# A change to a kernel

A Trainium2 kernel in Tile for eight cores. Each change is traced through the code before it is run; then its result is given, and at the end why.

## The inputs

From the reference program:

~~~python
D_MODEL = 2048
BATCH = 1
SEQ = 256
DEPTH = 2
GRID_W = 64
N_MIXERS = 2
HEAD_DIM = 128
A_HEADS = 16
A_KV_HEADS = 4
ROPE_THETA = 10000.0
A_Q_BLOCK = 128
A_QKV_WIDTH = (A_HEADS + 2 * A_KV_HEADS) * HEAD_DIM
B_GROUPS = ((128, 1), (512, 4), (2048, 16))
B_HEADS_PER_GROUP = 8
B_Q_BLOCK = 64
B_WIDTH = len(B_GROUPS) * B_HEADS_PER_GROUP * HEAD_DIM
B_QKV_WIDTH = 3 * B_WIDTH
REL_BUCKETS = 32
REL_MAX_DISTANCE = 1024
D_FF = 5632
CONV_WIDTH = 3
EPS = 1e-6
NEG_INF = -1e30
N_A_LAYERS = (DEPTH + 1) // 2
N_B_LAYERS = DEPTH // 2
kernel_name = "hybrid_axial_gqa_dilated_convffn_encoder"
_drawn_inputs = setup_float32
def setup_float32(seed: int = 0) -> dict:
    key = jax.random.key(0)
    ks = jax.random.split(key, 16)
    f32 = jnp.float32
    nrm = lambda k, shape, sc: jax.random.normal(k, shape, f32) * sc
    return {
        "x": jax.random.normal(ks[0], (BATCH, SEQ, D_MODEL), f32),
        "a_w_qkv": nrm(ks[1], (N_A_LAYERS, D_MODEL, A_QKV_WIDTH), D_MODEL ** -0.5),
        "a_w_o": nrm(ks[2], (N_A_LAYERS, A_HEADS * HEAD_DIM, D_MODEL), (A_HEADS * HEAD_DIM) ** -0.5),
        "a_q_gain": 1.0 + nrm(ks[3], (N_A_LAYERS, HEAD_DIM), 0.02),
        "a_k_gain": 1.0 + nrm(ks[4], (N_A_LAYERS, HEAD_DIM), 0.02),
        "b_w_qkv": nrm(ks[5], (N_B_LAYERS, D_MODEL, B_QKV_WIDTH), D_MODEL ** -0.5),
        "b_w_o": nrm(ks[6], (N_B_LAYERS, B_WIDTH, D_MODEL), B_WIDTH ** -0.5),
        "rel_bias": nrm(ks[7], (REL_BUCKETS, len(B_GROUPS) * B_HEADS_PER_GROUP), 0.5),
        "mix_norm": 1.0 + nrm(ks[8], (DEPTH, D_MODEL), 0.02),
        "ffn_norm": 1.0 + nrm(ks[9], (DEPTH, D_MODEL), 0.02),
        "w_up": nrm(ks[10], (DEPTH, D_MODEL, 2 * D_FF), D_MODEL ** -0.5),
        "conv_w": nrm(ks[11], (DEPTH, CONV_WIDTH, 2 * D_FF), CONV_WIDTH ** -0.5),
        "conv_b": nrm(ks[12], (DEPTH, 2 * D_FF), 0.01),
        "w_down": nrm(ks[13], (DEPTH, D_FF, D_MODEL), D_FF ** -0.5),
        "final_norm": 1.0 + nrm(ks[14], (D_MODEL,), 0.02),
    }
def setup_float32(seed=0):
    import zlib
    import numpy as np
    out = dict(_drawn_inputs(seed))
    spreads = {}
    factors = {'a_q_gain': 8.0,
     'a_k_gain': 8.0,
     'mix_norm': 8.0,
     'conv_b': 5.507,
     'final_norm': 21.625,
     'ffn_norm': 4.929,
     'rel_bias': 3.565}
    for name, (base, spread) in spreads.items():
        noise = np.random.default_rng([zlib.crc32(name.encode()), seed]).standard_normal(out[name].shape)
        drawn = base * np.exp(spread * noise) if base else spread * noise
        out[name] = __import__('jax').numpy.asarray(drawn.astype(out[name].dtype))
    for name, factor in factors.items():
        out[name] = (out[name] * factor).astype(out[name].dtype)
    return out
def setup_inputs():
    return {k: jnp.asarray(v).astype(jnp.bfloat16) for k, v in setup_float32(0).items()}
~~~

## The kernel

This version passes the check below.

~~~python
import math
import ml_dtypes
import numpy as np
import concourse.bass as bass
from concourse import mybir
BF = mybir.dt.bfloat16
F32 = mybir.dt.float32
F16 = mybir.dt.float16
I32 = mybir.dt.int32
ALU = mybir.AluOpType
ACTF = mybir.ActivationFunctionType
AX = mybir.AxisListType
G8 = [list(range(8))]
ALL = ("core_a", "core_b", "hbm")
EPS = 1e-6
SCALE = 128 ** -0.5
NEG = -1e30
FF = 704
def input_shard_spec():
    return {
        "a_w_o": (None, None, ALL),
        "b_w_o": (None, None, ALL),
        "w_down": (None, ALL, None),
        "ffn_norm": (None, ALL),
        "final_norm": (ALL,),
    }
def _bf(a):
    return np.ascontiguousarray(np.asarray(a, np.float32).astype(ml_dtypes.bfloat16))
def _bucket(rel):
    nb, max_exact = 16, 8
    base = np.where(rel > 0, nb, 0)
    n = np.abs(rel)
    nf = np.maximum(n, 1).astype(np.float32)
    large = max_exact + (
        np.log(nf / np.float32(max_exact)) / np.float32(math.log(1024 / max_exact)) * np.float32(nb - max_exact)
    ).astype(np.int32)
    large = np.minimum(large, nb - 1)
    return base + np.where(n < max_exact, n, large)
def _rope_tables():
    pos = np.arange(256)
    inv = (10000.0 ** (-np.arange(32, dtype=np.float64) / 32)).astype(np.float32)
    rows = (pos // 64).astype(np.float32)[:, None] * inv[None]
    cols = (pos % 64).astype(np.float32)[:, None] * inv[None]
    t = [np.cos(rows), np.cos(cols), -np.sin(rows), -np.sin(cols), np.sin(rows), np.sin(cols)]
    return np.stack(t, axis=1).astype(np.float32)
def kernel(tc, ins, outs):
    nc = tc.nc
    out = outs[0]
    pid = nc.sync.partition_id()
    ident_np = np.eye(128)
    c_ident = nc.inline_tensor(_bf(np.stack([ident_np, ident_np[::-1]], axis=1)), name="c_ident")
    c_identf = nc.inline_tensor(ident_np.astype(np.float32), name="c_identf")
    c_rope = nc.inline_tensor(np.ascontiguousarray(_rope_tables().reshape(2, 128, 6, 32).transpose(1, 0, 2, 3)), name="c_rope")
    delta = np.arange(511) - 255
    oh = np.zeros((32, 512), np.float32)
    oh[_bucket(delta), np.arange(511)] = 1.0
    c_oh = nc.inline_tensor(_bf(oh), name="c_oh")
    mk = np.full((24, 512), NEG, np.float32)
    for g, dil in enumerate((1, 4, 16)):
        ok = (np.abs(delta) <= 64 * dil) & (delta % dil == 0)
        mk[g * 8:(g + 1) * 8, :511][:, ok] = 0.0
    c_mask = nc.inline_tensor(mk, name="c_mask")
    with tc.sbuf_pool(name="const", bufs=1) as cp, tc.sbuf_pool(name="wts", bufs=1) as wp, \
            tc.sbuf_pool(name="big", bufs=1) as bp, tc.sbuf_pool(name="work", bufs=2) as kp, \
            tc.psum_pool(name="ps", bufs=8) as pp, \
            tc.tile_pool(name="dr", bufs=1, space=bass.MemoryType.DRAM) as dp:
        def bank(shape=(128, 512), dt=F32, name="bk"):
            return pp.tile(list(shape), dt, name=name, tag="bk")
        chain = []
        def after(inst, on, why):
            tc.add_manual_dep(inst.ins, on.ins.name, mybir.DependencyInfo(mybir.DependencyClass.Sync, mybir.DependencyReason.DATA), reason=why)
        def load(out_, in_):
            d = nc.sync.dma_start(out=out_, in_=in_)
            if len(chain) >= 3:
                after(d, chain[-3], "pace")
            chain.append(d)
            return d
        ordered = tc.manual_schedule(engines={mybir.EngineType.PE, mybir.EngineType.DVE, mybir.EngineType.Activation, mybir.EngineType.SP})
        ordered.__enter__()
        x_sb = [bp.tile([128, 2048], BF, name=f"x_sb{t}", tag=("A", "A2")[t]) for t in range(2)]
        ident = cp.tile([128, 2, 128], BF, name="ident")
        idb = ident[:, 0, :]
        flip = ident[:, 1, :]
        grow0 = cp.tile([16, 128], BF, name="grow0")
        grow = cp.tile([8, 128], BF, name="grow")
        rope = bp.tile([128, 2, 6, 32], F32, name="rope", tag="oy0")
        gqk = cp.tile([128, 2, 128], BF, name="gqk")
        nc.sync.dma_start(out=x_sb[0][:], in_=ins["x"][0, 0:128, :])
        nc.scalar.dma_start(out=ident[:], in_=c_ident[:, :, :])
        nc.scalar.dma_start(out=grow0[:], in_=ins["mix_norm"][0, :].rearrange("(k p) -> k p", p=128))
        nc.scalar.dma_start(out=gqk[:, 0, :], in_=ins["a_q_gain"][0, :].partition_broadcast(128))
        nc.scalar.dma_start(out=gqk[:, 1, :], in_=ins["a_k_gain"][0, :].partition_broadcast(128))
        nc.scalar.dma_start(out=rope[:], in_=c_rope[:, :, :, :])
        wqa = wp.tile([128, 16, 512], BF, name="wqa", tag="wqa")
        aq = ins["a_w_qkv"]
        kv = pid // 2
        for c in range(4):
            rows = slice(c * 512, (c + 1) * 512)
            ks = slice(c * 4, (c + 1) * 4)
            nc.sync.dma_start(out=wqa[:, ks, 0:256], in_=aq[0, rows, bass.ds(pid * 256, 256)].rearrange("(k p) c -> p k c", p=128))
            nc.sync.dma_start(out=wqa[:, ks, 256:384], in_=aq[0, rows, bass.ds(kv * 128 + 2048, 128)].rearrange("(k p) c -> p k c", p=128))
            nc.sync.dma_start(out=wqa[:, ks, 384:512], in_=aq[0, rows, bass.ds(kv * 128 + 2560, 128)].rearrange("(k p) c -> p k c", p=128))
            if c == 0:
                nc.sync.dma_start(out=x_sb[1][:], in_=ins["x"][0, 128:256, :])
        def small(out_, in_):
            nc.sync.dma_start(out=out_, in_=in_)
        identf = cp.tile([128, 128], F32, name="identf")
        small(identf[:], c_identf[:, :])
        xres = cp.tile([128, 2, 256], BF, name="xres")
        small(xres[:], ins["x"][0, :, bass.ds(pid * 256, 256)].rearrange("(t p) c -> p t c", p=128))
        small(grow[0:4, :], ins["ffn_norm"][:, :].rearrange("l (k p) -> (l k) p", p=128))
        small(grow[4:6, :], ins["mix_norm"][1, bass.ds(pid * 256, 256)].rearrange("(k p) -> k p", p=128))
        small(grow[6:8, :], ins["final_norm"][:].rearrange("(k p) -> k p", p=128))
        onesf = cp.tile([128, 128], F32, name="onesf")
        nc.vector.memset(onesf[:], 1.0)
        oneb = cp.tile([128, 1], BF, name="oneb")
        nc.vector.memset(oneb[:], 1.0)
        nhalf = cp.tile([128, 4], F32, name="nhalf")
        nc.vector.memset(nhalf[:], -0.5)
        dummy = cp.tile([128, 1], F32, name="dummy")
        def preload(func):
            nc.scalar.activation(dummy[:], nhalf[:, 0:1], func)
        idh = cp.tile([128, 128], F16, name="idh")
        nc.vector.tensor_copy(idh[:], idb)
        ssx = cp.tile([128, 2], F32, name="ssx")
        junk = bp.tile([128, 2048], BF, name="junk", tag="hx0")
        xT = [bp.tile([128, 16, 128], BF, name=f"xT{t}", tag=("B", "B2")[t]) for t in range(2)]
        wqs = wqa[:].bitcast(F16)
        gTa = cp.tile([128, 16], F32, name="gTa")
        pq = [bank(), bank()]
        def x_in(t):
            nc.scalar.activation(junk[:], x_sb[t][:], ACTF.Square, accum_out=ssx[:, t:t + 1])
            for gk in range(2):
                pt = bank([128, 8, 128], BF)
                for k in range(8):
                    kb = gk * 8 + k
                    nc.tensor.transpose(pt[:, k, :], x_sb[t][:, kb * 128:(kb + 1) * 128], idb)
                nc.vector.tensor_copy(xT[t][:, gk * 8:(gk + 1) * 8, :], pt[:])
        def qkv_mm(c, t):
            for kb in range(c * 4, c * 4 + 4):
                nc.tensor.matmul(pq[t][:], xT[t][:, kb, :], wqs[:, kb, :], start=kb == 0, stop=kb == 15)
        def fold(c):
            for kb in range(c * 4, c * 4 + 4):
                nc.vector.tensor_scalar(wqs[:, kb, :], wqa[:, kb, :], gTa[:, kb:kb + 1], None, ALU.mult)
        preload(ACTF.Exp)
        x_in(0)
        pg = bank([128, 16], BF)
        nc.tensor.transpose(pg[:], grow0[:], idb[0:16, 0:16])
        nc.vector.tensor_copy(gTa[:], pg[:])
        fold(0)
        qkv_mm(0, 0)
        x_in(1)
        qkv_mm(0, 1)
        cg = bp.tile([128, 2, 3, 128], F32, name="cg", tag="act")
        sg = bp.tile([128, 2, 3, 128], F32, name="sg", tag="qkT")
        for t in range(2):
            for hh in range(3):
                gi = gqk[:, 0 if hh < 2 else 1, :].rearrange("p (a b c) -> p a b c", a=2, b=2)
                cv_ = cg[:, t, hh, :].rearrange("p (a b c) -> p a b c", a=2, b=2)
                sv_ = sg[:, t, hh, :].rearrange("p (a b c) -> p a b c", a=2, b=2)
                for b in range(2):
                    nc.gpsimd.tensor_tensor(cv_[:, :, b, :], rope[:, t, 0:2, :], gi[:, :, b, :], ALU.mult)
                    nc.gpsimd.tensor_tensor(sv_[:, :, b, :], rope[:, t, 2 + 2 * b:4 + 2 * b, :], gi[:, :, 1 - b, :], ALU.mult)
        rstd = cp.tile([128, 2], F32, name="rstd")
        rstd2 = cp.tile([128, 2], F32, name="rstd2")
        fold(1)
        for t in range(2):
            qkv_mm(1, t)
        nc.vector.tensor_scalar(rstd[:], ssx[:], 1.0 / 2048, EPS, ALU.mult, ALU.add)
        nc.vector.reciprocal(rstd2[:], rstd[:])
        nc.vector.tensor_scalar(rstd2[:], rstd2[:], 1.0 / 128, None, ALU.mult)
        nc.gpsimd.tensor_tensor(rstd[:], rstd[:], nhalf[:, 0:2], ALU.pow)
        for c in range(2, 4):
            fold(c)
            for t in range(2):
                qkv_mm(c, t)
        woa = [bp.tile([128, 8, 256], BF, name=f"woa{i}", tag=("A", "A2")[i]) for i in range(2)]
        crow = cp.tile([88, 128], BF, name="crow")
        cw = ins["conv_w"].rearrange("l t n -> (l t) n")
        cb = ins["conv_b"]
        aux = bp.tile([32, 2048], BF, name="aux", tag="B")
        oh_sb = aux[:, 0:512]
        ln = aux[0:24, 512:1024]
        mask_sb = aux[0:24, 1024:2048].bitcast(F32)
        rb = cp.tile([32, 24], BF, name="rb")
        smalls = []
        for gv in range(2):
            for lt in range(6):
                smalls.append((crow[gv * 30 + lt * 5:gv * 30 + lt * 5 + 5, :], cw[lt, bass.ds(pid * FF + gv * 5632, 640)].rearrange("(c p) -> c p", p=128)))
            smalls.append((crow[60:66, gv * 64:(gv + 1) * 64], cw[:, bass.ds(pid * FF + gv * 5632 + 640, 64)]))
            for l in range(2):
                smalls.append((crow[66 + gv * 10 + l * 5:71 + gv * 10 + l * 5, :], cb[l, bass.ds(pid * FF + gv * 5632, 640)].rearrange("(c p) -> c p", p=128)))
            smalls.append((crow[86:88, gv * 64:(gv + 1) * 64], cb[:, bass.ds(pid * FF + gv * 5632 + 640, 64)]))
        smalls += [(oh_sb, c_oh[:, :]), (mask_sb, c_mask[:, :]), (rb[:], ins["rel_bias"][:, :])]
        def some_small(n):
            for _ in range(min(n, len(smalls))):
                small(*smalls.pop(0))
        def load_up(l):
            w = wp.tile([128, 16, 2 * FF], BF, name=f"wup{l}", tag="wup")
            w5 = wp.tile([128, 16, 128], BF, name=f"w5{l}", tag="w5")
            for r in range(8):
                for gv in range(2):
                    load(w[:, r * 2:(r + 1) * 2, gv * FF:(gv + 1) * FF],
                         ins["w_up"][l, r * 256:(r + 1) * 256, bass.ds(pid * FF + gv * 5632, FF)].rearrange("(k p) c -> p k c", p=128))
                    some_small(1)
            return w, w5
        def load_down(l):
            w = wp.tile([128, 6, 2048], BF, name=f"wdn{l}", tag="wdn")
            for c in range(5):
                for h in range(2):
                    load(w[:, c, h * 1024:(h + 1) * 1024], ins["w_down"][l, c * 128:(c + 1) * 128, h * 1024:(h + 1) * 1024])
            load(w[0:64, 5, :], ins["w_down"][l, 640:704, :])
            return w
        for i in range(2):
            for h in range(2):
                load(woa[i][:, h * 4:h * 4 + 4], ins["a_w_o"][0, i * 1024 + h * 512:i * 1024 + h * 512 + 512].rearrange("(k p) c -> p k c", p=128))
                some_small(2)
        wup0 = load_up(0)
        some_small(99)
        qT = bp.tile([128, 3, 256], F32, name="qTa", tag="qTa")
        va = cp.tile([128, 2, 128], F16, name="va")
        cs = cp.tile([128, 2, 3], F32, name="cs")
        scq = cp.tile([128, 2, 2], F32, name="scq")
        nscq = cp.tile([128, 2, 2], F32, name="nscq")
        rq = []
        for t in range(2):
            qk = pq[t][:, 0:384]
            ssh = kp.tile([128, 3], F32, name="ssh")
            for hh in (2, 0, 1):
                nc.scalar.activation(junk[:, hh * 128:(hh + 1) * 128], pq[t][:, hh * 128:(hh + 1) * 128], ACTF.Square, accum_out=ssh[:, hh:hh + 1])
            t1 = kp.tile([128, 3, 128], F32, name="t1", tag="wa")
            nc.vector.tensor_tensor(t1[:], qk.rearrange("p (h d) -> p h d", h=3), cg[:, t], ALU.mult)
            t2 = kp.tile([128, 3, 128], F32, name="t2", tag="wb")
            t2v = t2[:].rearrange("p h (a b c) -> p (h a) b c", a=2, b=2)
            qkv_ = qk.rearrange("p (x b c) -> p x b c", x=6, b=2)
            sgv = sg[:, t].rearrange("p h (a b c) -> p (h a) b c", a=2, b=2)
            for b in range(2):
                nc.vector.tensor_tensor(t2v[:, :, b, :], qkv_[:, :, 1 - b, :], sgv[:, :, b, :], ALU.mult)
            nc.vector.tensor_tensor(t1[:], t1[:], t2[:], ALU.add)
            nc.vector.tensor_scalar(cs[:, t], ssh[:], rstd2[:, t:t + 1], EPS, ALU.mult, ALU.add)
            nc.gpsimd.tensor_tensor(cs[:, t], cs[:, t], nhalf[:, 0:3], ALU.pow)
            rq.append(t1)
        ptq = [bank([128, 3, 128], F32) for _ in range(2)]
        for t in range(2):
            for hh in range(2):
                nc.tensor.transpose(ptq[t][:, hh, :], rq[t][:, hh, :], identf[:])
            nc.scalar.copy(qT[:, 0:2, t * 128:(t + 1) * 128], ptq[t][:, 0:2])
        for t in range(2):
            kk = kp.tile([128, 128], F32, name="kk", tag="dg")
            nc.vector.tensor_scalar(kk[:], rq[t][:, 2, :], cs[:, t, 2:3], rstd[:, t:t + 1], ALU.mult, ALU.mult)
            nc.tensor.transpose(ptq[t][:, 2, :], kk[:], identf[:])
        for t in range(2):
            nc.vector.tensor_scalar(scq[:, t], cs[:, t, 0:2], rstd[:, t:t + 1], SCALE, ALU.mult, ALU.mult)
            nc.scalar.copy(qT[:, 2, t * 128:(t + 1) * 128], ptq[t][:, 2])
        nc.vector.tensor_scalar(nscq[:], scq[:], -1.0, None, ALU.mult)
        for t in range(2):
            nc.scalar.activation(va[:, t, :], pq[t][:, 384:512], ACTF.Copy, scale=rstd[:, t:t + 1])
        def allgather(dst, src, stream):
            with tc.collective(replica_groups=G8, shared_outs=[dst], sems=1, stream=stream) as cc:
                (recv,) = cc.sems
                inc = cc.remote_dma_broadcast_einops(dst, src, remote_sem=recv, repeat="R p f -> S p R f")
                cc.wait_inc(recv, inc, acquire=[dst])
        def alltoall(dst, src, stream):
            with tc.collective(replica_groups=G8, shared_outs=[dst], sems=1, stream=stream) as cc:
                (recv,) = cc.sems
                inc = cc.remote_dma_broadcast_einops(dst, src, remote_sem=recv, rearrange="R p (S f) -> S p R f")
                cc.wait_inc(recv, inc, acquire=[dst])
        psc = [[bank([128, 256], F32) for _ in range(2)] for _ in range(2)]
        pA = [kp.tile([128, 2, 256], F16, name="pA", tag="wa") for _ in range(2)]
        mxA = cp.tile([128, 2, 2], F32, name="mxA")
        lsA = cp.tile([128, 2, 2], F32, name="lsA")
        pTA = [kp.tile([128, 2, 2, 128], F16, name="pT", tag="wb") for _ in range(2)]
        def a_max(t, hh):
            m = mxA[:, t, hh:hh + 1]
            nc.vector.tensor_reduce(m, psc[t][hh][:], AX.X, ALU.max)
            nc.vector.tensor_tensor(m, m, nscq[:, t, hh:hh + 1], ALU.mult)
            nc.scalar.activation(pA[t][:, hh, :], psc[t][hh][:], ACTF.Exp, bias=m, scale=scq[:, t, hh:hh + 1], accum_out=lsA[:, t, hh:hh + 1])
        def a_norm(t, hh):
            nc.vector.reciprocal(lsA[:, t, hh:hh + 1], lsA[:, t, hh:hh + 1])
            nc.vector.tensor_scalar(pA[t][:, hh, :], pA[t][:, hh, :], lsA[:, t, hh:hh + 1], None, ALU.mult)
        oall = [None, None]
        def a_tail(t):
            pt = bank([128, 2, 2, 128], F16)
            for kb in range(2):
                for hh in range(2):
                    nc.tensor.transpose(pt[:, kb, hh, :], pA[t][:, hh, kb * 128:(kb + 1) * 128], idh[:])
            nc.vector.tensor_copy(pTA[t][:, 0], pt[:, 0])
            nc.scalar.copy(pTA[t][:, 1], pt[:, 1])
            po = bank([128, 256], F32)
            for kb in range(2):
                nc.tensor.matmul(po[:], va[:, kb, :], pTA[t][:, kb].rearrange("p h q -> p (h q)"), start=kb == 0, stop=kb == 1)
            osend = kp.tile([128, 256], F16, name="osend", tag="wc")
            nc.vector.tensor_copy(osend[:], po[:])
            orecv = bp.tile([128, 8, 256], F16, name=f"oall{t}", tag=f"oy{t}")
            allgather(orecv[:], osend[:], f"s{t}")
            oall[t] = orecv
        for t in range(2):
            for hh in range(2):
                nc.tensor.matmul(psc[t][hh][:], qT[:, hh, t * 128:(t + 1) * 128], qT[:, 2, :], start=True, stop=True)
        a_max(0, 0)
        a_max(0, 1)
        a_norm(0, 0)
        a_max(1, 0)
        a_norm(0, 1)
        a_max(1, 1)
        a_tail(0)
        a_norm(1, 0)
        a_norm(1, 1)
        a_tail(1)
        preload(ACTF.Silu)
        stok = cp.tile([128, 2], F32, name="stok")
        sinv = cp.tile([128, 2], F32, name="sinv")
        sbc = cp.tile([128, 256], F32, name="sbc")
        nc.vector.tensor_scalar(stok[:].bitcast(I32), rstd[:].bitcast(I32), 0x7F800000, None, ALU.bitwise_and)
        nc.vector.reciprocal(sinv[:], stok[:])
        for t in range(2):
            dg0 = kp.tile([128, 128], F32, name="dg")
            nc.vector.tensor_scalar(dg0[:], identf[:], stok[:, t:t + 1], None, ALU.mult)
            pb0 = bank([128, 128], F32)
            nc.tensor.matmul(pb0[:], onesf[:], dg0[:], start=True, stop=True)
            nc.scalar.copy(sbc[:, t * 128:(t + 1) * 128], pb0[:])
        hres = cp.tile([128, 2, 256], F32, name="hres")
        for t in range(2):
            pr = bank([128, 2, 128], BF)
            for j in range(2):
                nc.tensor.transpose(pr[:, j, :], xres[:, t, j * 128:(j + 1) * 128], idb)
            nc.vector.tensor_copy(hres[:, :, t * 128:(t + 1) * 128], pr[:])
        gT = cp.tile([128, 8], F32, name="gT")
        pg = bank([128, 8], BF)
        nc.tensor.transpose(pg[:], grow[:], idb[0:8, 0:8])
        nc.vector.tensor_copy(gT[:], pg[:])
        def wo_mm(w, xall, nper, t, kb_of):
            ph = [bank([128, 128], F32) for _ in range(2)]
            for j in range(2):
                n = 0
                for r in range(8):
                    for m in range(nper):
                        nc.tensor.matmul(ph[j][:], w(kb_of(r, m))[:, j * 128:(j + 1) * 128], xall[:, r, m * 128:(m + 1) * 128],
                                         start=n == 0, stop=n == 8 * nper - 1)
                        n += 1
            return ph
        def wo_stage(w, xall, nper, t, kb_of, gain_col, stream, hd):
            ph = wo_mm(w, xall, nper, t, kb_of)
            msg = kp.tile([128, 258], F16, name="msg", tag="msgj0")
            sq = kp.tile([128, 2, 128], BF, name="sq", tag="sqj0")
            ts = slice(t * 128, (t + 1) * 128)
            for j in range(2):
                nc.vector.tensor_tensor(hres[:, j, ts], ph[j][:], hres[:, j, ts], ALU.add)
                nc.scalar.activation(sq[:, j, :], hres[:, j, ts], ACTF.Square)
                nc.vector.scalar_tensor_tensor(msg[:, j * 128:(j + 1) * 128], hres[:, j, ts], gT[:, gain_col + j:gain_col + j + 1], sbc[:, ts], ALU.mult, ALU.mult)
            pss = bank([128, 1], F32)
            for j in range(2):
                nc.tensor.matmul(pss[:], sq[:, j, :], oneb[:], start=j == 0, stop=j == 1)
            nc.scalar.copy(msg[:, 256:258].bitcast(F32), pss[:])
            recv = bp.tile([128, 8, 258], F16, name=f"hx{t}", tag=f"hx{t}")
            allgather(recv[:].bitcast(F32), msg[:].bitcast(F32), stream)
            hd.append(recv)
        def rstd_row(recv_ssq, dst_row, t):
            nc.vector.tensor_reduce(dst_row, recv_ssq, AX.X, ALU.add)
            nc.vector.tensor_scalar(dst_row, dst_row, 1.0 / 2048, EPS, ALU.mult, ALU.add)
            nc.gpsimd.tensor_tensor(dst_row, dst_row, nhalf[:, 0:1], ALU.pow)
            nc.vector.tensor_tensor(dst_row, dst_row, sinv[:, t:t + 1], ALU.mult)
        def rstd_diag(dst_row):
            dg = kp.tile([128, 128], F32, name="dg")
            nc.vector.tensor_scalar(dg[:], identf[:], dst_row, None, ALU.mult)
            return dg
        def rstd_bc(dg, dst_col):
            pb = bank([128, 128], F32)
            nc.tensor.matmul(pb[:], onesf[:], dg[:], start=True, stop=True)
            nc.scalar.copy(dst_col, pb[:])
        def ssq_view(recv, off):
            return recv[:, :, off:off + 2].bitcast(F32).rearrange("p r o -> p (r o)")
        def up_stage(l, hx, w):
            rrow = kp.tile([128, 2], F32, name="rrow")
            rbc = kp.tile([128, 256], F32, name="rbc")
            pu = [bank([128, 2, 256], F32) for _ in range(6)]
            def lhs(i, gv, kb):
                if i < 5:
                    return w[0][:, kb, gv * FF + i * 128:gv * FF + (i + 1) * 128]
                return w[1][:, kb, :]
            act = bp.tile([128, 6, 256], F16, name=f"act{l}", tag="act")
            nc.gpsimd.memset(act[64:128, 5, :], 0.0)
            rstd_row(ssq_view(hx[0], 256), rrow[:, 0:1], 0)
            dgs = [rstd_diag(rrow[:, 0:1])]
            for r in range(8):
                for gv in range(2):
                    nc.vector.tensor_copy(w[1][:, 2 * r:2 * r + 2, gv * 64:(gv + 1) * 64], w[0][:, 2 * r:2 * r + 2, gv * FF + 640:gv * FF + 704])
                for i in range(6):
                    for gv in range(2 if i < 5 else 1):
                        for j in range(2):
                            nc.tensor.matmul(pu[i][:, gv, 0:128], lhs(i, gv, 2 * r + j), hx[0][:, r, j * 128:(j + 1) * 128],
                                             start=r == 0 and j == 0 and gv == 0, stop=r == 7 and j == 1, skip_group_check=True)
            rstd_bc(dgs[0], rbc[:, 0:128])
            rstd_row(ssq_view(hx[1], 256), rrow[:, 1:2], 1)
            dgs.append(rstd_diag(rrow[:, 1:2]))
            order = (5, 0, 1, 2, 3, 4)
            st = {}
            def wcol(i, gv, tap):
                if i < 5:
                    col = gv * 30 + l * 15 + tap * 5 + i if tap < 3 else 66 + gv * 10 + l * 5 + i
                else:
                    col = 60 + l * 3 + tap if tap < 3 else 86 + l
                return cvT[:, col:col + 1]
            def conv1(i):
                for gv in range(2 if i < 5 else 1):
                    us = kp.tile([128, 256], F32, name=f"us{gv}")
                    nc.vector.tensor_tensor(us[:], pu[i][:, gv, :], rbc[:], ALU.mult)
                    c = kp.tile([128, 256], F32, name=f"cv{gv}", bufs=3)
                    nc.scalar.activation(c[:], us[:], ACTF.Identity, bias=wcol(i, gv, 3), scale=wcol(i, gv, 1))
                    d = None
                    if i in (0, 1, 2, 3):
                        d = kp.tile([128, 256], F32, name=f"cd{gv}", tag=("wa", "wb")[gv])
                        nc.scalar.activation(d[:], us[:], ACTF.Identity, scale=wcol(i, gv, 2))
                    st[i, gv] = (us, c, d)
            def conv2(i):
                for gv in range(2 if i < 5 else 1):
                    us, c, d = st[i, gv]
                    nc.vector.scalar_tensor_tensor(c[:, 1:256], us[:, 0:255], wcol(i, gv, 0), c[:, 1:256], ALU.mult, ALU.add)
                    if d is not None:
                        nc.gpsimd.tensor_tensor(c[:, 0:255], c[:, 0:255], d[:, 1:256], ALU.add)
                    else:
                        nc.vector.scalar_tensor_tensor(c[:, 0:255], us[:, 1:256], wcol(i, gv, 2), c[:, 0:255], ALU.mult, ALU.add)
            def glu(i):
                c = st[i, 0][1]
                if i < 5:
                    nc.scalar.activation(c[:], c[:], ACTF.Silu)
                    nc.vector.tensor_tensor(act[:, i, :], c[:], st[i, 1][1][:], ALU.mult)
                else:
                    vl = kp.tile([128, 256], F32, name="vl", tag="us1")
                    nc.scalar.activation(c[0:64, :], c[0:64, :], ACTF.Silu)
                    nc.scalar.copy(vl[0:64, :], c[64:128, :])
                    nc.vector.tensor_tensor(act[0:64, 5, :], c[0:64, :], vl[0:64, :], ALU.mult)
            for n, i in enumerate(order):
                for gv in range(2 if i < 5 else 1):
                    for r in range(8):
                        for j in range(2):
                            nc.tensor.matmul(pu[i][:, gv, 128:256], lhs(i, gv, 2 * r + j), hx[1][:, r, j * 128:(j + 1) * 128],
                                             start=False, stop=r == 7 and j == 1, skip_group_check=True)
                    if n == 0 and gv == 0:
                        rstd_bc(dgs[1], rbc[:, 128:256])
                conv1(i)
                if n > 0:
                    conv2(order[n - 1])
                if n > 1:
                    glu(order[n - 2])
            conv2(order[5])
            glu(order[4])
            glu(order[5])
            return act
        def down_mm(j, act, w, pd, cs_):
            for c in cs_:
                for s_ in range(8):
                    nc.tensor.matmul(pd[s_ // 2][:, s_ % 2, :], w[:, c, s_ * 256 + j * 128:s_ * 256 + (j + 1) * 128], act[:, c, :],
                                     start=c == 5 and s_ % 2 == 0, stop=c == 4, skip_group_check=True)
        def down_send(l, j, pd):
            snd = bp.tile([128, 8, 256], F16, name=f"snd{l}{j}", tag="B" if j == 0 else "B2")
            for s2 in range(4):
                if s2 % 2 == 0:
                    nc.scalar.copy(snd[:, 2 * s2:2 * s2 + 2, :], pd[s2][:])
                else:
                    nc.vector.tensor_copy(snd[:, 2 * s2:2 * s2 + 2, :], pd[s2][:])
            rcv = bp.tile([128, 8, 256], F16, name=f"rcv{l}{j}", tag="A" if j == 0 else "A2")
            alltoall(rcv[:], snd[:].rearrange("p s f -> p (s f)"), f"s{j}")
            return rcv
        def down_reduce(j, rcv, gain_col):
            pr = bank([128, 256], F32)
            for r in range(8):
                nc.tensor.matmul(pr[:], idh[:], rcv[:, r, :], start=r == 0, stop=r == 7)
            nc.vector.tensor_tensor(hres[:, j, :], pr[:], hres[:, j, :], ALU.add)
            msg = kp.tile([128, 260], F16, name=f"msgj{j}")
            sq = kp.tile([128, 256], BF, name=f"sqj{j}")
            nc.scalar.activation(sq[:], hres[:, j, :], ACTF.Square)
            nc.vector.scalar_tensor_tensor(msg[:, 0:256], hres[:, j, :], gT[:, gain_col + j:gain_col + j + 1], sbc[:], ALU.mult, ALU.mult)
            return msg, sq
        def ssq_mm(sqs):
            pss = bank([128, 2], F32)
            for t in range(2):
                for j in range(2):
                    nc.tensor.matmul(pss[:, t:t + 1], sqs[j][:, t * 128:(t + 1) * 128], oneb[:], start=j == 0, stop=j == 1)
            return pss
        hx = []
        for t in range(2):
            wo_stage(lambda kb: woa[kb // 8][:, kb % 8], oall[t], 2, t, lambda r, m: 2 * r + m, 0, f"s{t + 2}", hx)
        cvT = cp.tile([128, 88], F32, name="cvT")
        pc = bank([128, 88], BF)
        nc.tensor.transpose(pc[:], crow[:], idb[0:88, 0:88])
        nc.vector.tensor_copy(cvT[:], pc[:])
        pl = bank([24, 512], F32)
        nc.tensor.matmul(pl[:], rb[:], oh_sb, start=True, stop=True)
        nc.vector.tensor_tensor(ln, pl[:], mask_sb, ALU.add)
        wdn = load_down(0)
        nc.gpsimd.memset(wdn[64:128, 5, :], 0.0)
        lines = dp.tile([24, 512], BF, name="lines")
        small(lines[:], ln)
        wqb = wp.tile([128, 16, 9, 128], BF, name="wqb", tag="wqb")
        wqv = wqb[:].rearrange("p (r j) n c -> p r j n c", j=2)
        for j in range(2):
            for j9 in (0, 1, 3, 4, 6, 7, 2, 5, 8):
                load(wqv[:, :, j, j9, :], ins["b_w_qkv"][0, :, bass.ds(pid * 128 + j9 * 1024, 128)].rearrange("(r j p) c -> p r j c", j=2, p=128)[:, :, j, :])
        mflip = cp.tile([128, 3, 384], BF, name="mflip")
        for g in range(3):
            base_ap = lines[bass.ds(pid + g * 8, 1), 0:384]
            small(mflip[:, g, :], bass.AP(base_ap.tensor, base_ap.offset, [[1, 128], [1, 384]], dep_tracking_offset=0))
        wob = wp.tile([128, 24, 256], BF, name="wob", tag="wqa")
        for c in range(4):
            load(wob[:, c * 6:(c + 1) * 6], ins["b_w_o"][0, c * 768:(c + 1) * 768].rearrange("(k p) c -> p k c", p=128))
        act = up_stage(0, hx, wup0)
        preload(ACTF.Exp)
        wup1 = load_up(1)
        pd = [bank([128, 2, 256], F32) for _ in range(4)]
        down_mm(0, act, wdn, pd, (5, 0, 1, 2, 3, 4))
        rcv0 = down_send(0, 0, pd)
        pd = [bank([128, 2, 256], F32) for _ in range(4)]
        down_mm(1, act, wdn, pd, (5, 0, 1, 2))
        msg0, sq0 = down_reduce(0, rcv0, 4)
        hj = [bp.tile([128, 8, 256], F16, name="hj0", tag="hx0"), bp.tile([128, 8, 260], F16, name="hj1", tag="hx1")]
        allgather(hj[0][:].bitcast(F32), msg0[:, 0:256].bitcast(F32), "s2")
        down_mm(1, act, wdn, pd, (3, 4))
        rcv1 = down_send(0, 1, pd)
        wdn = load_down(1)
        pqk = [bank([128, 2, 256], F32) for _ in range(3)]
        pv = [bank([128, 384], F32) for _ in range(2)]
        def qk_mm(j, g, c):
            for r in range(8):
                nc.tensor.matmul(pqk[g][:, c, :], wqb[:, 2 * r + j, 3 * g + c, :], hj[j][:, r, 0:256],
                                 start=j == 0 and c == 0 and r == 0, stop=j == 1 and r == 7, skip_group_check=True)
        def v_mm(j, t):
            for r in range(8):
                nc.tensor.matmul(pv[t][:].rearrange("p (g d) -> p g d", g=3), hj[j][:, r, t * 128:(t + 1) * 128],
                                 wqb[:, 2 * r + j, :, :].rearrange("p (g c) d -> p g c d", c=3)[:, :, 2, :],
                                 start=j == 0 and r == 0, stop=j == 1 and r == 7)
        qk_mm(0, 0, 0)
        qk_mm(0, 0, 1)
        msg1, sq1 = down_reduce(1, rcv1, 4)
        qk_mm(0, 1, 0)
        pss = ssq_mm((sq0, sq1))
        nc.vector.tensor_copy(msg1[:, 256:260].bitcast(F32), pss[:])
        allgather(hj[1][:].bitcast(F32), msg1[:].bitcast(F32), "s3")
        qk_mm(0, 1, 1)
        qk_mm(0, 2, 0)
        qk_mm(0, 2, 1)
        v_mm(0, 0)
        v_mm(0, 1)
        rrow = kp.tile([128, 2], F32, name="rrow")
        rbc = kp.tile([128, 256], F32, name="rbc")
        sv = hj[1][:, :, 256:260].bitcast(F32)
        dgs = []
        for t in range(2):
            rstd_row(sv[:, :, t], rrow[:, t:t + 1], t)
            dgs.append(rstd_diag(rrow[:, t:t + 1]))
        qk_mm(1, 0, 0)
        qk_mm(1, 0, 1)
        for t in range(2):
            rstd_bc(dgs[t], rbc[:, t * 128:(t + 1) * 128])
        rbq = kp.tile([128, 256], F32, name="rbq", tag="cv0", bufs=3)
        nc.vector.tensor_scalar(rbq[:], rbc[:], SCALE, None, ALU.mult)
        qkT = bp.tile([128, 3, 2, 256], F16, name="qkT", tag="qkT")
        vb = bp.tile([128, 2, 3, 128], F16, name="vb", tag="qTa")
        def qk_out(g):
            nc.vector.tensor_tensor(qkT[:, g, 0, :], pqk[g][:, 0, :], rbq[:], ALU.mult)
            nc.vector.tensor_tensor(qkT[:, g, 1, :], pqk[g][:, 1, :], rbc[:], ALU.mult)
        qk_out(0)
        for g in range(1, 3):
            qk_mm(1, g, 0)
            qk_mm(1, g, 1)
            qk_out(g)
        psA = [None, None]
        psB = [None, None]
        pB = [kp.tile([128, 3, 256], F16, name="pB", tag="wa") for _ in range(2)]
        lsB = [None, None]
        def b_scores(t):
            psA[t] = bank([128, 2, 256], F32)
            psB[t] = bank([128, 256], F32)
            for g in range(3):
                dst = psA[t][:, g, :] if g < 2 else psB[t][:]
                nc.tensor.matmul(dst, qkT[:, g, 0, t * 128:(t + 1) * 128], qkT[:, g, 1, :], start=True, stop=False)
                nc.tensor.matmul(dst, flip, mflip[:, g, 128 - 128 * t:384 - 128 * t], start=False, stop=True)
        def b_max(t):
            mx3 = kp.tile([128, 2], F32, name="mx3")
            nc.vector.tensor_reduce(mx3[:, 0:1], psA[t][:], AX.XY, ALU.max)
            nc.vector.tensor_reduce(mx3[:, 1:2], psB[t][:], AX.X, ALU.max)
            mx = kp.tile([128, 1], F32, name="mxB")
            nc.vector.tensor_reduce(mx[:], mx3[:], AX.X, ALU.max)
            nc.vector.tensor_scalar(mx[:], mx[:], -1.0, None, ALU.mult)
            lsB[t] = kp.tile([128, 2], F32, name="lsB")
            nc.scalar.activation(pB[t][:, 0:2, :], psA[t][:], ACTF.Exp, bias=mx[:], accum_out=lsB[t][:, 0:1])
            nc.scalar.activation(pB[t][:, 2, :], psB[t][:], ACTF.Exp, bias=mx[:], accum_out=lsB[t][:, 1:2])
        def b_norm(t):
            l1 = kp.tile([128, 1], F32, name="l1")
            nc.vector.tensor_tensor(l1[:], lsB[t][:, 0:1], lsB[t][:, 1:2], ALU.add)
            nc.vector.reciprocal(l1[:], l1[:])
            nc.vector.tensor_scalar(pB[t][:], pB[t][:], l1[:], None, ALU.mult)
        yall = [None, None]
        def b_tail(t):
            pt = bank([128, 3, 2, 128], F16)
            pT = kp.tile([128, 3, 2, 128], F16, name="pTB", tag="wb")
            for g in range(3):
                for kb in range(2):
                    nc.tensor.transpose(pt[:, g, kb, :], pB[t][:, g, kb * 128:(kb + 1) * 128], idh[:])
            nc.vector.tensor_copy(pT[:, 0:2], pt[:, 0:2])
            nc.scalar.copy(pT[:, 2], pt[:, 2])
            po = bank([128, 3, 128], F32)
            for g in range(3):
                for kb in range(2):
                    nc.tensor.matmul(po[:, g, :], vb[:, kb, g, :], pT[:, g, kb, :], start=kb == 0, stop=kb == 1)
            ysend = kp.tile([128, 384], F16, name="ysend", tag="wc")
            nc.vector.tensor_copy(ysend[:], po[:].rearrange("p g q -> p (g q)"))
            yall[t] = bp.tile([128, 8, 384], F16, name=f"yall{t}", tag=f"oy{t}")
            allgather(yall[t][:], ysend[:], f"s{t}")
        for t in range(2):
            v_mm(1, t)
            nc.scalar.activation(vb[:, t].rearrange("p g d -> p (g d)"), pv[t][:], ACTF.Copy, scale=rrow[:, t:t + 1])
            b_scores(t)
            b_max(t)
            if t == 0:
                b_norm(0)
        b_tail(0)
        b_norm(1)
        b_tail(1)
        preload(ACTF.Silu)
        hx = []
        for t in range(2):
            wo_stage(lambda kb: wob[:, kb], yall[t], 3, t, lambda r, m: m * 8 + r, 2, f"s{t + 2}", hx)
        nc.gpsimd.memset(wdn[64:128, 5, :], 0.0)
        act = up_stage(1, hx, wup1)
        def fdown_mm(t, pd, cs_):
            for c in cs_:
                for s_ in range(8):
                    for j in range(2):
                        nc.tensor.matmul(pd[s_ // 2][:, s_ % 2, j, :], wdn[:, c, s_ * 256 + j * 128:s_ * 256 + (j + 1) * 128], act[:, c, t * 128:(t + 1) * 128],
                                         start=c == 5 and s_ % 2 == 0 and j == 0, stop=c == 4, skip_group_check=True)
        def fsend(t, pd):
            snd = bp.tile([128, 8, 256], F16, name=f"fsnd{t}", tag=("B", "B2")[t])
            for s2 in range(4):
                src = pd[s2][:].rearrange("p s j f -> p s (j f)")
                if s2 % 2 == 0:
                    nc.scalar.copy(snd[:, 2 * s2:2 * s2 + 2, :], src)
                else:
                    nc.vector.tensor_copy(snd[:, 2 * s2:2 * s2 + 2, :], src)
            rcv = bp.tile([128, 8, 256], F16, name=f"frcv{t}", tag=("A", "A2")[t])
            alltoall(rcv[:], snd[:].rearrange("p s f -> p (s f)"), f"s{t}")
            return rcv
        def freduce(t, rcv):
            pr = bank([128, 2, 128], F32)
            ts = slice(t * 128, (t + 1) * 128)
            for r in range(8):
                nc.tensor.matmul(pr[:].rearrange("p j f -> p (j f)"), idh[:], rcv[:, r, :], start=r == 0, stop=r == 7)
            msg = kp.tile([128, 2, 128], F16, name="msgf", tag="msgj0")
            sq = kp.tile([128, 2, 128], BF, name="sqf", tag="sqj0")
            for j in range(2):
                nc.vector.tensor_tensor(hres[:, j, ts], pr[:, j, :], hres[:, j, ts], ALU.add)
                nc.scalar.activation(sq[:, j, :], hres[:, j, ts], ACTF.Square)
                nc.vector.scalar_tensor_tensor(msg[:, j, :], hres[:, j, ts], gT[:, 6 + j:7 + j], sbc[:, ts], ALU.mult, ALU.mult)
            fin = kp.tile([128, 258], F16, name="fin", tag="wc")
            pf = bank([128, 2, 128], F16)
            for j in range(2):
                nc.tensor.transpose(pf[:, j, :], msg[:, j, :], idh[:])
            pss = bank([128, 1], F32)
            for j in range(2):
                nc.tensor.matmul(pss[:], sq[:, j, :], oneb[:], start=j == 0, stop=j == 1)
            nc.vector.tensor_copy(fin[:, 0:256], pf[:].rearrange("p j f -> p (j f)"))
            nc.scalar.copy(fin[:, 256:258].bitcast(F32), pss[:])
            frecv = bp.tile([128, 8, 258], F16, name=f"frecv{t}", tag=f"hx{t}")
            allgather(frecv[:].bitcast(F32), fin[:].bitcast(F32), f"s{t + 2}")
            return frecv
        def fout(t, frecv):
            fr = kp.tile([128, 1], F32, name="fr")
            rstd_row(ssq_view(frecv, 256), fr[:], t)
            osb = bp.tile([128, 2048], BF, name=f"osb{t}", tag=("oy0", "oy1")[t])
            nc.vector.tensor_scalar(osb[:].rearrange("p (r f) -> p r f", r=8), frecv[:, :, 0:256], fr[:], None, ALU.mult)
            nc.sync.dma_start(out=out[0, t * 128:(t + 1) * 128, :], in_=osb[:])
        pd = [bank([128, 2, 2, 128], F32) for _ in range(4)]
        fdown_mm(0, pd, (5, 0, 1, 2, 3, 4))
        rcv0 = fsend(0, pd)
        pd = [bank([128, 2, 2, 128], F32) for _ in range(4)]
        fdown_mm(1, pd, (5, 0, 1, 2))
        fr0 = freduce(0, rcv0)
        fdown_mm(1, pd, (3, 4))
        rcv1 = fsend(1, pd)
        fout(0, fr0)
        fr1 = freduce(1, rcv1)
        fout(1, fr1)
        ordered.__exit__(None, None, None)
~~~

## The check

Each version is built for the chip and then run in the instruction-level simulator with its race detector on. The run must end, and the outputs must be finite and agree with the reference within bounds. A version can fail by a data race, a semaphore race, a deadlock, NaN or inf, wrong values, a read of memory that it has not written, or a refusal by the build. The simulator fills memory that was never written with NaN and refuses most reads of bytes that still belong to an earlier tile. Tile gives a tile its slot at its first write; tiles of one tag take their slots in the order in which the code first writes them, while other ready work may be reordered; a deadlock over slots is found when the kernel is built. The race detector takes semaphore waits and drains, with what follows from them, as order. Queue order serves between TensorE's matmuls and transposes, except in the row-tile case below; on another engine it does not order a compute instruction's write after an earlier compute instruction's read, whatever the distance. It also counts as data races, when nothing orders them, two engines on one PSUM bank and 32-partition quadrant, reads included; two matmuls from different row tiles of one tiling mode into one bank and quadrant; and two Pool instructions in which different Q7 cores both read or both write the same 16 partitions, the cores being counted from each operand's start partition. A wait on an engine's compute instruction covers its earlier compute instructions. Most reads of SBUF or PSUM bytes last written under another tensor's name are refused, padding included.

## Change 1, to the kernel above

~~~diff
--- before.py
+++ after.py
@@ -69,12 +69,16 @@
         chain = []
         def after(inst, on, why):
             tc.add_manual_dep(inst.ins, on.ins.name, mybir.DependencyInfo(mybir.DependencyClass.Sync, mybir.DependencyReason.DATA), reason=why)
-        def load(out_, in_):
+        def load(out_, in_, depth=3):
             d = nc.sync.dma_start(out=out_, in_=in_)
-            if len(chain) >= 3:
-                after(d, chain[-3], "pace")
+            if len(chain) >= depth:
+                after(d, chain[-depth], "pace")
             chain.append(d)
             return d
+        gates = {}
+        def opens(name, inst):
+            for d in gates.pop(name, []):
+                after(d, inst, name)
         ordered = tc.manual_schedule(engines={mybir.EngineType.PE, mybir.EngineType.DVE, mybir.EngineType.Activation, mybir.EngineType.SP})
         ordered.__enter__()
         x_sb = [bp.tile([128, 2048], BF, name=f"x_sb{t}", tag=("A", "A2")[t]) for t in range(2)]
@@ -200,9 +204,11 @@
             w5 = wp.tile([128, 16, 128], BF, name=f"w5{l}", tag="w5")
             for r in range(8):
                 for gv in range(2):
-                    load(w[:, r * 2:(r + 1) * 2, gv * FF:(gv + 1) * FF],
+                    d = load(w[:, r * 2:(r + 1) * 2, gv * FF:(gv + 1) * FF],
                          ins["w_up"][l, r * 256:(r + 1) * 256, bass.ds(pid * FF + gv * 5632, FF)].rearrange("(k p) c -> p k c", p=128))
-                    some_small(1)
+                    if l == 0 and r >= 6:
+                        gates.setdefault("up0", []).append(d)
+                    some_small(2)
             return w, w5
         def load_down(l):
             w = wp.tile([128, 6, 2048], BF, name=f"wdn{l}", tag="wdn")
@@ -370,7 +376,7 @@
             nc.scalar.copy(dst_col, pb[:])
         def ssq_view(recv, off):
             return recv[:, :, off:off + 2].bitcast(F32).rearrange("p r o -> p (r o)")
-        def up_stage(l, hx, w):
+        def up_stage(l, hx, w, mid=None):
             rrow = kp.tile([128, 2], F32, name="rrow")
             rbc = kp.tile([128, 256], F32, name="rbc")
             pu = [bank([128, 2, 256], F32) for _ in range(6)]
@@ -380,17 +386,21 @@
                 return w[1][:, kb, :]
             act = bp.tile([128, 6, 256], F16, name=f"act{l}", tag="act")
             nc.gpsimd.memset(act[64:128, 5, :], 0.0)
-            rstd_row(ssq_view(hx[0], 256), rrow[:, 0:1], 0)
-            dgs = [rstd_diag(rrow[:, 0:1])]
             for r in range(8):
                 for gv in range(2):
                     nc.vector.tensor_copy(w[1][:, 2 * r:2 * r + 2, gv * 64:(gv + 1) * 64], w[0][:, 2 * r:2 * r + 2, gv * FF + 640:gv * FF + 704])
                 for i in range(6):
                     for gv in range(2 if i < 5 else 1):
                         for j in range(2):
-                            nc.tensor.matmul(pu[i][:, gv, 0:128], lhs(i, gv, 2 * r + j), hx[0][:, r, j * 128:(j + 1) * 128],
-                                             start=r == 0 and j == 0 and gv == 0, stop=r == 7 and j == 1, skip_group_check=True)
+                            mm = nc.tensor.matmul(pu[i][:, gv, 0:128], lhs(i, gv, 2 * r + j), hx[0][:, r, j * 128:(j + 1) * 128],
+                                                  start=r == 0 and j == 0 and gv == 0, stop=r == 7 and j == 1, skip_group_check=True)
+                            opens(f"up{l}", mm)
+                if r == 1:
+                    rstd_row(ssq_view(hx[0], 256), rrow[:, 0:1], 0)
+                    dgs = [rstd_diag(rrow[:, 0:1])]
             rstd_bc(dgs[0], rbc[:, 0:128])
+            if mid is not None:
+                mid()
             rstd_row(ssq_view(hx[1], 256), rrow[:, 1:2], 1)
             dgs.append(rstd_diag(rrow[:, 1:2]))
             order = (5, 0, 1, 2, 3, 4)
@@ -406,7 +416,8 @@
                     us = kp.tile([128, 256], F32, name=f"us{gv}")
                     nc.vector.tensor_tensor(us[:], pu[i][:, gv, :], rbc[:], ALU.mult)
                     c = kp.tile([128, 256], F32, name=f"cv{gv}", bufs=3)
-                    nc.scalar.activation(c[:], us[:], ACTF.Identity, bias=wcol(i, gv, 3), scale=wcol(i, gv, 1))
+                    bias = wcol(i, gv, 3) if i == 5 else 0.0
+                    nc.scalar.activation(c[:], us[:], ACTF.Identity, bias=bias, scale=wcol(i, gv, 1))
                     d = None
                     if i in (0, 1, 2, 3):
                         d = kp.tile([128, 256], F32, name=f"cd{gv}", tag=("wa", "wb")[gv])
@@ -420,16 +431,21 @@
                         nc.gpsimd.tensor_tensor(c[:, 0:255], c[:, 0:255], d[:, 1:256], ALU.add)
                     else:
                         nc.vector.scalar_tensor_tensor(c[:, 0:255], us[:, 1:256], wcol(i, gv, 2), c[:, 0:255], ALU.mult, ALU.add)
+            def silu(i):
+                c = st[i, 0][1]
+                if i < 5:
+                    nc.scalar.activation(c[:], c[:], ACTF.Silu, bias=wcol(i, 0, 3))
+                else:
+                    nc.scalar.activation(c[0:64, :], c[0:64, :], ACTF.Silu)
+                    vl = kp.tile([128, 256], F32, name="vl", tag="wc")
+                    nc.scalar.copy(vl[0:64, :], c[64:128, :])
+                    st[i, 1] = vl
             def glu(i):
                 c = st[i, 0][1]
                 if i < 5:
-                    nc.scalar.activation(c[:], c[:], ACTF.Silu)
-                    nc.vector.tensor_tensor(act[:, i, :], c[:], st[i, 1][1][:], ALU.mult)
+                    nc.vector.scalar_tensor_tensor(act[:, i, :], st[i, 1][1][:], wcol(i, 1, 3), c[:], ALU.add, ALU.mult)
                 else:
-                    vl = kp.tile([128, 256], F32, name="vl", tag="us1")
-                    nc.scalar.activation(c[0:64, :], c[0:64, :], ACTF.Silu)
-                    nc.scalar.copy(vl[0:64, :], c[64:128, :])
-                    nc.vector.tensor_tensor(act[0:64, 5, :], c[0:64, :], vl[0:64, :], ALU.mult)
+                    nc.vector.tensor_tensor(act[0:64, 5, :], c[0:64, :], st[i, 1][0:64, :], ALU.mult)
             for n, i in enumerate(order):
                 for gv in range(2 if i < 5 else 1):
                     for r in range(8):
@@ -438,13 +454,17 @@
                                              start=False, stop=r == 7 and j == 1, skip_group_check=True)
                     if n == 0 and gv == 0:
                         rstd_bc(dgs[1], rbc[:, 128:256])
+                if n > 1:
+                    silu(order[n - 2])
                 conv1(i)
+                if n > 1:
+                    glu(order[n - 2])
                 if n > 0:
                     conv2(order[n - 1])
-                if n > 1:
-                    glu(order[n - 2])
+            silu(order[4])
             conv2(order[5])
             glu(order[4])
+            silu(order[5])
             glu(order[5])
             return act
         def down_mm(j, act, w, pd, cs_):
@@ -482,29 +502,33 @@
         for t in range(2):
             wo_stage(lambda kb: woa[kb // 8][:, kb % 8], oall[t], 2, t, lambda r, m: 2 * r + m, 0, f"s{t + 2}", hx)
         cvT = cp.tile([128, 88], F32, name="cvT")
-        pc = bank([128, 88], BF)
-        nc.tensor.transpose(pc[:], crow[:], idb[0:88, 0:88])
-        nc.vector.tensor_copy(cvT[:], pc[:])
-        pl = bank([24, 512], F32)
-        nc.tensor.matmul(pl[:], rb[:], oh_sb, start=True, stop=True)
-        nc.vector.tensor_tensor(ln, pl[:], mask_sb, ALU.add)
+        lines = dp.tile([24, 512], BF, name="lines")
+        def mid0():
+            pc = bank([128, 88], BF)
+            nc.tensor.transpose(pc[:], crow[:], idb[0:88, 0:88])
+            nc.vector.tensor_copy(cvT[:], pc[:])
+            pl = bank([24, 512], F32)
+            nc.tensor.matmul(pl[:], rb[:], oh_sb, start=True, stop=True)
+            nc.vector.tensor_tensor(ln, pl[:], mask_sb, ALU.add)
+            small(lines[:], ln)
         wdn = load_down(0)
         nc.gpsimd.memset(wdn[64:128, 5, :], 0.0)
-        lines = dp.tile([24, 512], BF, name="lines")
-        small(lines[:], ln)
+        act = up_stage(0, hx, wup0, mid0)
         wqb = wp.tile([128, 16, 9, 128], BF, name="wqb", tag="wqb")
         wqv = wqb[:].rearrange("p (r j) n c -> p r j n c", j=2)
         for j in range(2):
             for j9 in (0, 1, 3, 4, 6, 7, 2, 5, 8):
-                load(wqv[:, :, j, j9, :], ins["b_w_qkv"][0, :, bass.ds(pid * 128 + j9 * 1024, 128)].rearrange("(r j p) c -> p r j c", j=2, p=128)[:, :, j, :])
+                src = ins["b_w_qkv"][0, :, bass.ds(pid * 128 + j9 * 1024, 128)].rearrange("(r j p) c -> p r j c", j=2, p=128)
+                for h in range(2):
+                    load(wqv[:, h * 4:h * 4 + 4, j, j9, :], src[:, h * 4:h * 4 + 4, j, :], depth=4)
         mflip = cp.tile([128, 3, 384], BF, name="mflip")
         for g in range(3):
             base_ap = lines[bass.ds(pid + g * 8, 1), 0:384]
             small(mflip[:, g, :], bass.AP(base_ap.tensor, base_ap.offset, [[1, 128], [1, 384]], dep_tracking_offset=0))
         wob = wp.tile([128, 24, 256], BF, name="wob", tag="wqa")
         for c in range(4):
-            load(wob[:, c * 6:(c + 1) * 6], ins["b_w_o"][0, c * 768:(c + 1) * 768].rearrange("(k p) c -> p k c", p=128))
-        act = up_stage(0, hx, wup0)
+            d = load(wob[:, c * 6:(c + 1) * 6], ins["b_w_o"][0, c * 768:(c + 1) * 768].rearrange("(k p) c -> p k c", p=128))
+            gates.setdefault("qkv1", []).append(d)
         preload(ACTF.Exp)
         wup1 = load_up(1)
         pd = [bank([128, 2, 256], F32) for _ in range(4)]
@@ -522,8 +546,10 @@
         pv = [bank([128, 384], F32) for _ in range(2)]
         def qk_mm(j, g, c):
             for r in range(8):
-                nc.tensor.matmul(pqk[g][:, c, :], wqb[:, 2 * r + j, 3 * g + c, :], hj[j][:, r, 0:256],
+                mm = nc.tensor.matmul(pqk[g][:, c, :], wqb[:, 2 * r + j, 3 * g + c, :], hj[j][:, r, 0:256],
                                  start=j == 0 and c == 0 and r == 0, stop=j == 1 and r == 7, skip_group_check=True)
+                if j == 1:
+                    opens("qkv1", mm)
         def v_mm(j, t):
             for r in range(8):
                 nc.tensor.matmul(pv[t][:].rearrange("p (g d) -> p g d", g=3), hj[j][:, r, t * 128:(t + 1) * 128],
~~~

### Trace

1. Hunks in order.
- `load` gains `depth=3`; `gates` and `opens` are new, adding Sync edges from a later instruction to DMAs already traced.
- `load_up`: the four layer-0 loads with `r >= 6` enter gate `up0`; `some_small(1)` becomes 2.
- `up_stage`: a `mid` argument; the first `rstd_row`/`rstd_diag` moves to after `r == 1`; every phase-1 matmul calls `opens`.
- `conv1`: bias 0.0 for i < 5. A new `silu` adds bias in Silu; `glu` adds the value bias with `scalar_tensor_tensor`; `vl` moves from tag `us1` to `wc`.
- The pipeline order of `silu`, `conv1`, `glu` and `conv2` changes.
- `cvT`, `pc`, `pl`, `ln` and the store to `lines` move into `mid0`; `wqb` loads split in two with depth 4; `up_stage(0)` is traced before them.
- `wob` loads enter gate `qkv1`, opened by the first `qk_mm` with `j == 1`.

2. Gate `up0`. SP is in `manual_schedule`, so a waiting load stalls all later SP work. `opens("up0", mm)` pops at r=0, i=0, gv=0, j=0, so only that first matmul opens it. It reads `w[0][:, 0, 0:128]` and `hx[0][:, 0, 0:128]`. The gated loads write k rows 12 to 15, elements from 12*1408 = 16896 on; the matmul reads elements 0 to 127. No read-after-write edge runs back to a gated load. The `w5` copies for r=6 and 7 need them, but on DVE these come after everything the first matmul uses. No cycle inside `up_stage`.

3. Does anything before the first matmul need SP work placed behind the gate? The small list holds per gv 6 + 1 + 2 + 1 = 10, so 20, plus 3 = 23. The four `woa` loads take 2 each, 8 in all; 15 remain, drained by `some_small(2)` in the first 8 of 16 `load_up` loads. The gated loads are numbers 12 to 15, so all smalls are ahead. With 1 per load, 12 would have gone before the first gated load and 3 would be left, so the 2 matters. `woa`, `grow` and `xres` are ahead too. Behind the gate stand `wdn`, `lines`, `wqb`, `mflip`, `wob`, `wup1`; the first matmul reads none.

4. Do the allgathers feeding `hx[0]` sit on SP? The code only calls `cc.remote_dma_broadcast_einops`; the issuing engine is not printed. On SP they would follow the gated loads and hang. Nothing printed puts them there.

5. Gate `qkv1`. It opens at `qk_mm(1, 0, 0)`, r=0. That needs `hj[1]`, hence `msg1`, `rcv1`, `down_mm` with the first `wdn`, and `wqb`. On SP, `wdn`, `lines`, `wqb` and `mflip` all precede `wob`. Behind it are `wup1` and the second `wdn`, first used in `up_stage(1)` and the final down projection. `wob` itself is first read by layer 1's `wo_stage`, later on PE. Paced loads after it wait for `chain[-3]`, which completes once the gate opens. No cycle.

6. Is an edge to a DMA traced earlier legal? `after` passes `on.ins.name`, and the edge is drawn at compile time; the own order of each engine listed in `manual_schedule` is kept and the graph is acyclic by steps 2 to 5.

7. `rstd_row` after r=1: `dgs` is bound before `rstd_bc(dgs[0], ...)`. DVE waits there for `hx[0]`, which PE needs as well. The following copies, r=2 on, are only delayed.

8. PSUM in `mid0`. Six `pu` banks are live, then `pb`, `pc`, `pl`, then the second `pb`: nine and ten over eight slots. Would a rotating slot rule give `pl` the slot of `pu[0]`, still live? Counting from `pu[0]` as 0 in the earlier order: `pd` 8 to 15, `pr` 16, `pqk[0]` 17, `pr` 18, `pqk[1]` 19, `pss` 20, `pqk[2]` 21, `pv` 22 and 23, `pb` 24 and 25. Number 25 would rotate to slot 1, that of `pqk[0]`, whose reader `qk_out(0)` needs `rbc` from number 25. Rotation would therefore deadlock the passing kernel, so slots come from a free pool. `pl` takes the slot of `pb` after `nc.scalar.copy(dst_col, pb[:])`, and the second `pb` takes one freed by DVE. Neither reader waits on later PE work.

9. `mid0` data: `crow`, `rb`, `oh_sb`, `mask_sb` are loaded by step 3. `cvT` is written before any `conv1` reads it. `ln` is written before `small(lines[:], ln)`, and that store is traced before the `mflip` reads. `aux` holds tag `B` until the store ends; `snd00` waits, and the store waits only for `wdn` on SP and DVE in `mid0`.

10. Arithmetic. `c` now lacks its bias for i < 5; Silu computes `silu(c + b0)` with a [128,1] fp32 bias, which the Trainium skill's ScalarE page allows beside func(scale * in + bias). `glu` is `(c1 + b1) * silu`, with `wcol(i, 1, 3)` at column 76 + 5l + i, the old column. Block 5 keeps its bias in `conv1`, for both halves. The edge taps are additive, so bias order does not matter beyond rounding.

11. Pipeline by hand, order (5,0,1,2,3,4). n=0: conv1(5). n=1: conv1(0), conv2(5). n=2: silu(5), conv1(1), glu(5), conv2(0). n=3: silu(0), conv1(2), glu(0), conv2(1). n=5: silu(2), conv1(4), glu(2), conv2(3). Tail: silu(3), conv2(4), glu(3), silu(4), glu(4). Every silu follows its conv2. `st[5, 1]` is set in silu(5) before glu(5).

12. Slots. `cv0` and `cv1` have 3: conv1 at n reuses the slot of n-3, released by a glu at n-1. `us` has 2: us(n) needs conv2(n-2), issued at n-1. `cd` likewise waits for Pool's conv2 at n-1. `vl` in `wc` follows `osend` twice, whose sends are done before `hx` exists at this core or are awaited; `ysend` then waits for glu(5). No ring forms. `vl[0:64]` is written in full before it is read, and both glu(5) inputs start at partition 0.

13. Space: `wc` goes from 768 to 1024 bytes, twice. wp: 16384+45056+4096+24576+36864 = 126976. bp: 16384+12288+4128+4160+9216 = 46176. kp: 2*10016+6144 = 26176. cp: 10912. Total 210240 against about 212,800, spare about 2,600. It fits.

14. `wqb` split: `src[:, h*4:h*4+4, j, :]` gives [128,4,128], matching `wqv[:, h*4:h*4+4, j, j9, :]`; h=0 and 1 cover r 0 to 7. Each load is a whole sub-block, and `qk_mm` waits through the tile's deps. Depth 4 changes pacing only.

15. Weighing: no race, wrong sum or unwritten read appears. The riskiest additions are the `up0` gate, closed by `some_small(2)` draining all smalls ahead of it and by the first matmul reading only k row 0, and the ninth bank in `mid0`, closed by the free pool. The residual risk is the unseen queue of the collectives. The forecast is a pass.

Verdict before the run: it passes the check (chance of passing: 84 in 100).

### Result

The version passed the check.

## Why change 1 passed

A near version deadlocked:

~~~text
concourse.bass_interp.DeadlockException: Deadlock detected!
Tile act1_1754 (needed by I-1755, InstMemset from kernel.py::388) is waiting for a slot of tag 'act' of pool 'big' (bufs=1); all of that tag's slots are held by act0_617.
Tile wdn1_1317 (needed by I-1745, InstMemset from kernel.py::650) is waiting for a slot of tag 'wdn' of pool 'wts' (bufs=1); all of that tag's slots are held by wdn0_596.
Tile us1_943 (needed by I-944, InstTensorTensor from kernel.py::417) is waiting for a slot of tag 'us1' (without tag= or offset=, a tile's tag is its name) of pool 'work' (bufs=2); all of that tag's slots are held by us1_894, vl_935.
[cut]
~~~

From that version to this one:

~~~diff
--- before.py
+++ after.py
@@ -438,5 +438,5 @@
                 else:
                     nc.scalar.activation(c[0:64, :], c[0:64, :], ACTF.Silu)
-                    vl = kp.tile([128, 256], F32, name="vl", tag="us1")
+                    vl = kp.tile([128, 256], F32, name="vl", tag="wc")
                     nc.scalar.copy(vl[0:64, :], c[64:128, :])
                     st[i, 1] = vl
~~~

The tightest place is tag `us1` of pool `work` (bufs=2). Change 1 issues `silu(order[n - 2])` before `conv1(i)`, and `glu(order[n - 2])` and `conv2(order[n - 1])` after it. DVE is under `manual_schedule`, so that order is kept.

The near version wrote `vl` with `tag="us1"`. Block 5 writes no `us1`. At n=1 `conv1(0)` takes one slot (us1_894), and at n=2 `silu(5)` takes the other (vl_935). Then `conv1(1)` needs us1_943 for I-944, an InstTensorTensor. us1_894 is freed only by `conv2(0)` and vl_935 only by `glu(5)`, both later on DVE than I-944. The message names these holders; the waits on `act` and `wdn` concern layer 1 and likely follow from it.

The deciding rule, from the code and the message: with bufs=2, a third tile cannot be written before one of its holders is released, and an in-order queue cannot reach a release behind the waiting write.

With `tag="wc"`, `us1` holds only blocks n-1 and n-2, and `conv2` of n-2 runs at n-1. In `wc`, `vl` follows only `osend` in layer 0 and `ysend` in layer 1, whose sends are issued before `up_stage`. In the kernel before the change, `vl` was written inside `glu(5)`, after `conv2(0)` had freed a slot and with its last reader next, so the tag could be shared.

On a chip. No chip run of this version is shown, and a pass in the simulator leaves that open.

The trace in hindsight. The forecast was right. Step 12 decided it: us(n) needs `conv2` of n-2, issued at n-1, and `vl` in `wc` makes no ring. It did not test `vl` in `us1`, though that was the move's purpose.

Step 3 is false in "so the 2 matters": with one small per load, the 3 left are the `oh_sb`, `mask_sb` and `rb` loads, read only in `mid0`, after the gate opens. Step 15 repeats it in "closed by `some_small(2)` draining all smalls ahead of it".

Step 4 rested on the collectives' unprinted issuing engine, and step 8 inferred slots from the earlier kernel. The pass shows neither deadlocks in the build and simulator.

To carry over. When a software pipeline is reordered on in-order engines, recount each shared tag at the new first writes: on an in-order queue no slot's releasing instruction may stand, or wait for work that stands, behind the write that needs the slot, including for a side tile that borrows the tag.
